# A change to a kernel

A Trainium2 kernel in raw Bass. Each change is traced through the code before it is run; then its result is given, and at the end why.

## The inputs

From the reference program:

~~~python
D_MODEL = 1024
BATCH = 1
SEQ = 1024
DEPTH = 1
DEC_BATCH = 1
DEC_SEQ = 512
PAST_LEN = 128
HEAD_DIM = 64
NA_HEADS = 8
WG_HEADS = 8
WG_KV_HEADS = 2
WG_GROUP = WG_HEADS // WG_KV_HEADS
NA_WIDTH = NA_HEADS * HEAD_DIM
WG_WIDTH = WG_HEADS * HEAD_DIM
WG_KV_WIDTH = WG_KV_HEADS * HEAD_DIM
MIX_WIDTH = NA_WIDTH + WG_WIDTH
IN_WIDTH = 3 * NA_WIDTH + WG_WIDTH + 2 * WG_KV_WIDTH
D_FF = -(-8 * D_MODEL // (3 * 256)) * 256
GRID_W = 64
NA_WIN_ROWS = 8
NA_WIN_COLS = 16
N_META = 16
WINDOW = 128
BLOCK = 128
T5_BUCKETS = 32
T5_MAX_DIST = 128
EPS = 1e-6
NEG_INF = -1e30
SPLITS = (NA_WIDTH, 2 * NA_WIDTH, 3 * NA_WIDTH, 3 * NA_WIDTH + WG_WIDTH,
          3 * NA_WIDTH + WG_WIDTH + WG_KV_WIDTH)
kernel_name = "hybrid_na_swa_encoder"
_drawn_inputs = setup_inputs
def setup_inputs(seed: int = 0) -> dict:
    key = jax.random.key(seed)
    ks = jax.random.split(key, 20)
    f32 = jnp.float32
    def nrm(k, shape, scale):
        return jax.random.normal(k, shape, f32) * scale
    def gain(k, shape):
        return 1.0 + 0.02 * jax.random.normal(k, shape, f32)
    return {
        "x_prompt": nrm(ks[0], (BATCH, SEQ, D_MODEL), 1.0),
        "x_sample": nrm(ks[1], (DEC_BATCH, DEC_SEQ, D_MODEL), 1.0),
        "meta_tokens": nrm(ks[2], (N_META, D_MODEL), 1.0),
        "t5_table": nrm(ks[3], (T5_BUCKETS, WG_HEADS), 0.1),
        "norm1_g": gain(ks[4], (DEPTH, D_MODEL)),
        "w_in": nrm(ks[5], (DEPTH, D_MODEL, IN_WIDTH), D_MODEL ** -0.5),
        "qn_a_g": gain(ks[6], (DEPTH, HEAD_DIM)),
        "kn_a_g": gain(ks[7], (DEPTH, HEAD_DIM)),
        "rpb_a": nrm(ks[8], (DEPTH, NA_HEADS, 2 * NA_WIN_ROWS - 1, 2 * NA_WIN_COLS - 1), 0.1),
        "qn_b_g": gain(ks[9], (DEPTH, HEAD_DIM)),
        "kn_b_g": gain(ks[10], (DEPTH, HEAD_DIM)),
        "sink_b": nrm(ks[11], (DEPTH, WG_HEADS), 0.5),
        "outn_a_g": gain(ks[12], (DEPTH, NA_WIDTH)),
        "outn_b_g": gain(ks[13], (DEPTH, WG_WIDTH)),
        "w_out": nrm(ks[14], (DEPTH, MIX_WIDTH, D_MODEL), MIX_WIDTH ** -0.5),
        "norm2_g": gain(ks[15], (DEPTH, D_MODEL)),
        "w_gate": nrm(ks[16], (DEPTH, D_MODEL, D_FF), D_MODEL ** -0.5),
        "w_up": nrm(ks[17], (DEPTH, D_MODEL, D_FF), D_MODEL ** -0.5),
        "w_down": nrm(ks[18], (DEPTH, D_FF, D_MODEL), D_FF ** -0.5),
    }
def setup_inputs(seed=0):
    import zlib
    import numpy as np
    out = dict(_drawn_inputs(seed))
    spreads = {}
    factors = {'qn_a_g': 4.822,
     'kn_a_g': 5.285,
     'qn_b_g': 4.968,
     'kn_b_g': 4.933,
     'sink_b': 8.0,
     'outn_a_g': 15.765,
     'outn_b_g': 15.586,
     'norm2_g': 5.117,
     't5_table': 3.443,
     'rpb_a': 3.094}
    for name, (base, spread) in spreads.items():
        noise = np.random.default_rng([zlib.crc32(name.encode()), seed]).standard_normal(out[name].shape)
        drawn = base * np.exp(spread * noise) if base else spread * noise
        out[name] = __import__('jax').numpy.asarray(drawn.astype(out[name].dtype))
    for name, factor in factors.items():
        out[name] = (out[name] * factor).astype(out[name].dtype)
    return out
~~~

## The kernel

This version passes the check below. Parts that the changes do not touch are left out, as marked.

~~~python
from contextlib import ExitStack
import numpy as np
import concourse.bass as bass
from concourse import mybir
F32 = mybir.dt.float32
F32R = mybir.dt.float32r
ALU = mybir.AluOpType
ACT = mybir.ActivationFunctionType
P = 128
D = 1024
KT = D // P
SEG = 512
NSEG = 3
NA = 8
HD = 64
META = 16
# ... lines 17 to 21 left out
WIN = 384
MK = META + 2
KEYS = MK + WIN
# ... lines 25 to 33 left out
REL_M = 271
# ... lines 35 to 45 left out
def hybrid_encoder_layer(nc, x_prompt, x_sample, meta_tokens, t5_table, norm1_g, w_in, qn_a_g, kn_a_g,
# ... lines 47 to 57 left out
        return nc.alloc_sbuf_tensor_at(name, list(shape), dtype, offset=BASE + offset)
    class Region:
        def __init__(self, offset):
            self.offset = offset
        def __call__(self, name, shape, dtype=F32):
            t = at(name, shape, dtype, self.offset)
            size = 4
            for s in shape[1:]:
                size *= s
            self.offset += -(-size // 32) * 32
            return t
# ... lines 69 to 115 left out
    s2 = Region(qm_at[2])
    qs = {"prompt": [[s2(f"qs_p{i}{j}", [P, 2 * SEG], F32R) for j in "hl"] for i in range(2)]}
    s2 = Region(v_at + 4 * 640 * 4)
    qs["sample"] = [[s2(f"qs_s{i}{j}", [P, SEG], F32R) for j in "hl"] for i in range(2)]
    bias = [s(f"bias{i}", [P, 3, KEYS]) for i in range(2)]
    bias_rows = s("bias_rows", [P, 3, WIN])
    mask_a = s("mask_a", [P, 3, WIN])
    logit = s("logit", [P, 4, KEYS])
# ... lines 124 to 130 left out
    rinv = s("rinv", [P, 2, 8])
    s = Region(qm_at[2] + KT * SEG * 4)
    woh, wol = s("woh", [P, KT, D], F32R), s("wol", [P, KT, D], F32R)
    woraw = [s(f"woraw{i}", [P, D]) for i in range(2)]
    msh = [s(f"msh{i}", [P, KT, P], F32R) for i in range(2)]
    msl = [s(f"msl{i}", [P, KT, P], F32R) for i in range(2)]
    junk2 = s("junk2", [P, D])
    osq = s("osq", [P, KT, P])
    osum = [s(f"osum{i}", [P, 2, P]) for i in range(2)]
    y_at = END - BASE - 12 * D * 4
    y_at -= y_at % 32
    assert s.offset <= y_at
    y = at("y", [P, 12, D], F32, y_at)
    s = Region(small)
    h2h, h2l = s("h2h", [P, KT, NSEG * SEG], F32R), s("h2l", [P, KT, NSEG * SEG], F32R)
    ffn_at = s.offset
    xn = [s(f"xn{i}", [P, D]) for i in range(2)]
    g2 = s("g2", [P, D])
    s = Region(ffn_at)
    graw, uraw, draw = (s(n, [P, KT, P]) for n in ("graw", "uraw", "draw"))
    gh, gl, uh, ul, dh, dl = (s(n, [P, KT, P], F32R) for n in ("gh", "gl", "uh", "ul", "dh", "dl"))
    act_f = s("act_f", [P, NSEG * SEG])
    acth, actl = s("acth", [P, NSEG * SEG], F32R), s("actl", [P, NSEG * SEG], F32R)
    assert s.offset <= y_at
    line_a_dram = nc.dram_tensor("line_a_dram", [6, NA, LEN_A], F32, kind="Internal").ap()
    line_b_dram = nc.dram_tensor("line_b_dram", [3, NA, LEN_B], F32, kind="Internal").ap()
    table_a = nc.dram_tensor("table_a", [2, 3, NA, P, WIN], F32, kind="Internal").ap()
    table_b = nc.dram_tensor("table_b", [3, NA, P, KEYS], F32, kind="Internal").ap()
    with ExitStack() as ctx:
        bank = [ctx.enter_context(nc.psum_tensor(f"bank{i}", [P, 512], F32)) for i in range(8)]
        def sem(name):
# ... lines 162 to 168 stand in the diff
        line_mm = sem("line_mm")
        line_sum = sem("line_sum")
        line_out = sem("line_out")
# ... lines 172 to 203 left out
        scored = sem("scored")
        maxed = sem("maxed")
        expd = sem("expd")
        p_turned = sem("p_turned")
        p_hi = sem("p_hi")
        p_lo = sem("p_lo")
        pv_done = sem("pv_done")
        m_turned = sem("m_turned")
        m_hi = sem("m_hi")
        m_lo = sem("m_lo")
        vm_ready = sem("vm_ready")
# ... lines 215 to 220 stand in the diff
        bias_full = sem("bias_full")
        wo_scaled = sem("wo_scaled")
        o_sq = sem("o_sq")
# ... lines 224 to 248 left out
        gate_lo = sem("gate_lo")
        up_hi = sem("up_hi")
        up_lo = sem("up_lo")
        down_hi = sem("down_hi")
        down_lo = sem("down_lo")
        gate_mm = sem("gate_mm")
        up_mm = sem("up_mm")
        down_mm = sem("down_mm")
        silu_done = sem("silu_done")
        act_done = sem("act_done")
        act_hi = sem("act_hi")
        act_lo = sem("act_lo")
        y_add = sem("y_add")
        stored = sem("stored")
        def wait(eng, s, v):
            if not isinstance(v, int) or v > 0:
                eng.wait_ge(s, v)
        def waits_apart(eng, *waits):
            for s, v in waits:
                wait(eng, s, v)
            eng.sem_inc(passed[eng.engine], 1)
# ... lines 270 to 272 left out
        def product(pe, out, lhs, rhs, start, stop):
            pe.matmul(out, lhs[0], rhs[0], start=start, stop=False, skip_group_check=True)
            pe.matmul(out, lhs[0], rhs[1], start=False, stop=False, skip_group_check=True)
            return pe.matmul(out, lhs[1], rhs[0], start=False, stop=stop, skip_group_check=True)
# ... lines 277 to 317 left out
        def v_dests(g, kind, i):
# ... lines 319 to 327 left out
            for b, p0, rows, t0 in parts:
                src = b[0:rows, :].rearrange("p (t f) -> p t f", f=P)
                dst = [v[p0:p0 + rows, t0:t0 + 4, bass.ds(c, P)] for v in (vh, vl)]
# ... lines 331 to 350 left out
        class Att:
# ... lines 352 to 359 left out
            def tile(self, p, hh, t):
                return TILE0[self.a] + (2 * p + hh) * self.nt + t
            def head(self, p, hh):
                return 8 * self.a + 2 * p + hh
            def staged(self, p, hh):
                return 10 * self.a + 2 * p + hh
            def q_parts(self, p, hh):
                rows = slice(64 * hh, 64 * hh + 64)
                out = []
                for j, g in enumerate(SEGS[self.seq]):
                    chunk = p + (0 if self.group == "A" else 4)
                    src = qm[rows, g, bass.ds(chunk, 1), :]
                    if self.group == "B":
                        src = src.rearrange("p o c -> p (o c)")
                        dst = [q[rows, j * SEG:(j + 1) * SEG] for q in self.qs[hh]]
                    else:
                        src = src.rearrange("p o (r t c) -> p (o t) r c", t=self.nt, c=self.cols)
                        dst = [q[rows, :].rearrange("p (t r c) -> p t r c", t=self.nt,
# ... lines 378 to 407 left out
            def o_parts(self, p, hh):
# ... lines 409 to 411 left out
                for half in range(self.nt // 4):
# ... lines 413 to 418 left out
                    for j, g in enumerate(SEGS[self.seq]):
                        dst = qm[rows, g, chunk, :].rearrange("p o (r t c) -> p (o t) r c", r=8, c=self.cols)
                        out.append((o[:, :, 8 * j:8 * j + 8, :], dst[:, 4 * half:4 * half + 4]))
                return out
            def v_of(self, p, hh):
                col = (p * 2 + hh) * HD if self.group == "A" else (p // 2) * HD + 512
                return [v[:, 0:self.nt, bass.ds(col, HD)] for v in (vh, vl)]
            def v_stage(self, hh):
                first = 4 * hh if self.seq == "sample" else 0
                return [v[:, first:first + self.nt, :] for v in (vsh, vsl)]
            def bias_load(self, p, hh):
# ... lines 430 to 432 left out
                src = table_a[0 if self.seq == "prompt" else 1]
# ... lines 434 to 436 left out
        def steps(eng, at_, step):
            def body(p, before):
                for hh in range(2):
                    for t in range(at_.nt):
                        step(p, hh, t, True, hh == 1 or before)
# ... lines 442 to 446 left out
        def back(at_, p, hh, t, lag, now, before):
            if t >= lag:
                return (p, hh, t - lag) if now else None
            if not before:
# ... lines 451 to 454 left out
        def mix_tile(i, slot):
            flat = qm[:, :, :, :].rearrange("p g k c -> p g (k c)")
            seg = flat[:, bass.ds(i // 2, 1), :].rearrange("p o (k c) -> p (o k) c", k=KT)
            return seg[:, :, bass.ds((i % 2) * 2 * P + slot * P, P)]
        def wrapped(p):
            return p % 4
        blk = ctx.enter_context(nc.Block())
        @blk.sync
        def _(sp):
            with nc.allow_non_contiguous_dma("bias rows of 31 and per-head gains"):
                sp.dma_start(ident[:, :], c_ident).then_inc(const_in, 16)
                sp.dma_start(head_mean[:, :], c_head_mean).then_inc(const_in, 16)
# ... lines 467 to 480 left out
                for q, seq in enumerate(("prompt", "sample")):
                    R, W = GEO[seq]
                    nt = NT[seq]
                    for k in range(3):
                        t = (0, 1, nt - 1)[k]
                        shift = (base_of_tile(t, nt) - t) * W
                        if seq == "sample":
# ... lines 488 to 492 left out
                        dst = line_a[row:row + 8, off:off + 15 * 3 * W]
                        dst = dst.rearrange("p (a b) -> p a b", b=3 * W)[:, :, 0:n]
                        sp.dma_start(dst, rpb_a[0, :, :, c0 + 15:c0 + 15 + n]).then_inc(line_in, 16)
# ... lines 496 to 499 left out
                for k in range(3):
                    m0 = P if k == 0 else 0
                    b0 = REL_M + (256, 128, 0)[k]
                    sp.dma_start(line_b_dram[k, :, 0:LEN_BM], line_b[:, m0:m0 + LEN_BM]).then_inc(line_out, 16)
                    sp.dma_start(line_b_dram[k, :, LEN_BM:LEN_BM + 511], line_b[:, b0:b0 + 511]).then_inc(line_out, 16)
                sp.wait_ge(line_out, 16 * 7)
            phase_end(sp, END_OF["setup"])
            def norm_loads(g):
                sp.dma_start(g1[g][:, :], norm1_g.broadcast_to((P, D))).then_inc(g_in, 16)
                for m, rows, _, src in norm_tiles(g):
                    wait(sp, turned, 2 * (m - 3) + 2)
                    sp.dma_start(xt[g][m % 3][0:rows, :], src).then_inc(x_in[m % 3], 16)
                phase_end(sp, END_OF[f"norm{g}"])
            def lay_out_a(q):
                R, W = GEO["prompt" if q == 0 else "sample"]
                for c in range(W):
                    src = line_a_dram[3 * q, 0:1, PAD_A + (R - 1) * 3 * W - c:][0]
                    src = bass.AP(src.tensor, src.offset, [[LEN_A, 3 * NA], [-3 * W, R], [1, WIN]])
                    dst = table_a[q].rearrange("k h (r c) j -> (k h) r c j", c=W)[:, :, c, :]
                    sp.dma_start(dst, src).then_inc(table_out, 16)
            def lay_out_b():
                for k0, n, off in ((0, MK, P - 1), (MK, WIN, LEN_BM + P - 1)):
                    src = line_b_dram[0, 0:1, off:][0]
                    src = bass.AP(src.tensor, src.offset, [[LEN_B, 3 * NA], [-1, P], [1, n]])
                    dst = table_b[:, :, :, k0:k0 + n].rearrange("k h p c -> (k h) p c")
                    sp.dma_start(dst, src).then_inc(table_out, 16)
# ... lines 526 to 540 left out
            def attention_loads(a):
                A = Att(a)
                if A.group == "A":
                    sp.dma_start(mask_a[:, :, :], c_mask_a[0 if A.seq == "prompt" else 1]).then_inc(att_const, 16)
                sp.wait_ge(table_out, 16 * (8 + 2 if a < 2 else 8 + 2 + 16))
                def load(p, hh):
                    dst, src = A.bias_load(p, hh)
                    sp.dma_start(dst, src).then_inc(bias_in[hh], 16)
# ... lines 549 to 578 left out
            sp.dma_start(y[:, 0:8, :], x_of["prompt"].rearrange("(t p) d -> p t d", p=P)).then_inc(y_in, 16)
            for k in range(KT):
                wait(sp, wo_lo, k - 1)
# ... lines 582 to 584 left out
            sp.dma_start(g2[:, :], norm2_g.broadcast_to((P, D))).then_inc(g2_in, 16)
# ... lines 586 to 588 left out
            def ffn_loads(f, first):
                for dst, src, s_in, s_free in ((graw, gate_cols[:, :, bass.ds(f * P, P)], gate_in, gate_lo),
# ... lines 591 to 593 left out
                    sp.dma_start(dst[:, :, :], src).then_inc(s_in, 16)
# ... lines 595 to 601 left out
            for t in range(12):
                sp.wait_ge(y_add, 24 * (NF - 1) + 2 * t + 2)
# ... lines 604 to 607 left out
        def _(pool):
# ... lines 609 to 622 left out
            def attention(a):
# ... lines 624 to 627 left out
                def stage(p, hh):
                    waits_apart(pool, (q_hi, A.staged(p, hh) + 1))
# ... lines 630 to 633 left out
                def masks(p, hh):
# ... lines 635 to 637 left out
                    for k in range(3):
                        b_, r_, m_ = (x.rearrange(order, k=3, c=A.cols) for x, order in (
                            (bias[hh][:, k, MK:KEYS], "p (k r c) -> p k r c"),
                            (bias_rows[:, k, :], "p (r k c) -> p k r c"),
                            (mask_a[:, k, :], "p (k r c) -> p k r c")))
                        op = pool.tensor_tensor(b_, r_, m_, ALU.add)
                    op.then_inc(bias_ready, 1)
                for hh in range(2):
                    stage(0, hh)
                for hh in range(2):
                    masks(0, hh)
# ... lines 649 to 666 stand in the diff
                            masks(p, 1)
                        if hh == 1:
                            masks(p + 1, 0)
                    if now and t == nt - 1:
                        h = A.head(p, hh)
                        waits_apart(pool, (o_done, h))
                        col = (p * 2 + hh) * HD if A.group == "A" else (p // 2) * HD + 512
                        for src, dst in ((vmh, bdh), (vml, bdl)):
                            v = f32(src[:, bass.ds(col, HD)]).rearrange("p (o d) -> p o d", o=1)
                            own = block[:, 0:nt].rearrange("p (t o) -> p t o", o=1)
                            op = pool.tensor_tensor(
                                dst[:, 0:nt * HD].rearrange("p (t d) -> p t d", d=HD),
                                v.broadcast_to((P, nt, HD)), own.broadcast_to((P, nt, HD)), ALU.mult)
                        op.then_inc(vm_ready, 1)
                        if hh == 1:
                            pool.wait_ge(vm_ready, h + 1)
# ... lines 683 to 699 left out
            with pool.Fori(0, 6) as i:
                for slot in range(2):
                    waits_apart(pool, (ms_hi, i * 2 + slot + 1))
# ... lines 703 to 714 left out
        def _(act):
            phase_end(act, END_OF["setup"])
            def norm(g):
# ... lines 718 to 724 left out
                for k, (m, rows, c0, _) in enumerate(tiles):
# ... lines 726 to 729 left out
                    act.activation(rms[0:rows, m:m + 1], ssq[0:rows, m:m + 1], ACT.Sqrt, bias=eps[0:rows, :],
                                   scale=1.0 / D).then_inc(rms_done, 1)
# ... lines 732 to 735 left out
            def weight_hi(g, it, slot, free):
# ... lines 737 to 739 left out
                act.activation(wh[slot][:, :, :], wraw[slot][:, :, :], ACT.Copy).then_inc(w_hi, 1)
            def project(g):
# ... lines 742 to 744 left out
                def body(it, kind, i):
                    normed_slots = (0, 1) if kind == "q" else (0,)
                    j0 = normed_number(g, kind, 0, i)
                    for slot in range(2):
# ... lines 749 to 756 left out
                        else:
                            act.wait_ge(v_turned, v_number(g, kind, i))
                            src, dst = us[0][2][:, 0:SEG], raw[1][:, 0:SEG]
                            if kind == "kv":
                                W = 16 if g == 2 else 8
                                src = src.rearrange("p (r t c) -> p t r c", r=8, c=W)
                                dst = dst.rearrange("p (t r c) -> p t r c", r=8, c=W)
                            op = act.activation(dst, src, ACT.Copy)
                            if g == 0:
                                src = us[1][2][:, 0:META].rearrange("p (o c) -> p o c", o=1)
                                op = act.activation(vtm[:, :].rearrange("p (o c) -> p o c", o=8),
                                                    src.broadcast_to((P, 8, META)), ACT.Copy)
# ... lines 769 to 778 left out
                    if kind != "q":
                        act.wait_ge(v_turned, v_number(g, kind, i) + 1)
                        for src, hi, _ in v_dests(g, kind, i):
                            op = act.activation(hi, src, ACT.Copy)
                        if g == 0:
                            c = 4 * P if kind == "kvb" else i * P
                            op = act.activation(vmh[:, bass.ds(c, P)], bank[5][:, 0:P], ACT.Copy)
                        op.then_inc(v_hi, 1)
                        act.wait_ge(normed, j0 + 1)
                        for x, hi, _, _ in k_parts(g, kind, i):
                            op = act.activation(hi, x, ACT.Copy)
                        op.then_inc(k_hi, 1)
                pairs(act, body)
                phase_end(act, END_OF[f"proj{g}"])
            def attention(a):
                A = Att(a)
# ... lines 795 to 802 stand in the diff
                for hh in range(2):
                    stage(0, hh, True)
                def step(p, hh, t, now, before):
                    if now:
                        n = A.tile(p, hh, t)
                        act.wait_ge(maxed, n + 1)
                        x = logit[:, t % 4, :]
                        act.activation(x, x, ACT.Exp, bias=negm[:, hh, t:t + 1], scale=-1.0,
                                       accum_out=lsum[:, hh, t:t + 1]).then_inc(expd, 1)
                    b = back(A, p, hh, t, 2, now, before)
                    if b:
                        m = A.tile(*b)
                        act.wait_ge(p_turned, m + 1)
                        if t == 2 and before:
                            act.wait_ge(m_turned, A.head(*head_before(p, hh)) + 1)
                        last_block = base_of_tile(b[2], nt) + 2
                        ago = 1 if A.seq == "prompt" else 2
                        wait(act, pv_done, m - b[2] + last_block - ago * nt + 1)
                        act.activation(A.pt_out(b[1], b[2])[0],
                                       bank[2 + b[2] % 2][:, 0:WIN].rearrange("p (k c) -> p k c", c=P), ACT.Copy
                                       ).then_inc(p_hi, 1)
                    if t == 2 and before:
                        h = A.head(*head_before(p, hh))
                        act.wait_ge(m_turned, h + 1)
                        rows = META * nt
# ... lines 828 to 837 stand in the diff
                        stage(p + 1, 1)
                steps(act, A, step)
                phase_end(act, END_OF[f"att{a}"])
# ... lines 841 to 849 left out
            for k in range(KT):
                act.wait_ge(wo_in[k % 2], 16 * (k // 2 + 1))
                act.activation(woraw[k % 2][:, :], woraw[k % 2][:, :], ACT.Copy,
                               scale=out_gain[:, k:k + 1]).then_inc(wo_scaled, 1)
                act.wait_ge(wo_scaled, k + 1)
                act.activation(woh[:, k, :], woraw[k % 2][:, :], ACT.Copy).then_inc(wo_hi, 1)
            def mix_hi(i, slot, first=False):
                if not first:
                    act.wait_ge(mix_mm, (i - 1) * 4 + slot * 2 + 2)
                act.activation(msh[slot][:, :, :], mix_tile(i, slot), ACT.Copy).then_inc(ms_hi, 1)
# ... lines 860 to 886 left out
            act.activation(rms[:, 0:12], ssq[:, 0:12], ACT.Sqrt, bias=eps[:, :], scale=1.0 / D).then_inc(y_root, 1)
# ... lines 888 to 896 left out
            def split_hi(rw, hi, s_in, s_mm, used, f, s_hi):
                act.wait_ge(s_in, (f + 1) * 16)
                if used is not None:
                    act.wait_ge(s_mm, used)
                act.activation(hi[:, :, :], rw[:, :, :], ACT.Copy).then_inc(s_hi, 1)
            split_hi(graw, gh, gate_in, gate_mm, None, 0, gate_hi)
            def ffn(f, first, last):
                split_hi(uraw, uh, up_in, up_mm, None if first else f * 3, f, up_hi)
                for u in range(3):
                    act.wait_ge(gate_mm, f * 3 + u + 1)
                    if not first:
                        act.wait_ge(act_lo, (f - 1) * 3 + u + 1)
                    act.activation(act_f[:, u * SEG:(u + 1) * SEG], bank[u][:, :], ACT.Silu
                                   ).then_inc(silu_done, 1)
# ... lines 911 to 913 left out
                for u in range(3):
                    act.wait_ge(act_done, f * 3 + u + 1)
# ... lines 916 to 924 left out
        def _(dve):
# ... lines 926 to 938 left out
            def norm(g):
# ... lines 940 to 947 left out
                for k, (m, rows, c0, _) in enumerate(tiles):
# ... lines 949 to 952 left out
                    dve.scalar_tensor_tensor(out=x, in0=x, scalar=rms[0:rows, m:m + 1], in1=g1[g][0:rows, :],
                                             op0=ALU.mult, op1=ALU.mult).then_inc(xn_done, 1)
# ... lines 955 to 994 left out
            def attention(a):
                A = Att(a)
                nt = A.nt
                if A.group == "A":
# ... lines 999 to 1002 left out
                    for hh in range(2):
                        dve.memset(bias[hh][:, :, 0:META], 0.0)
                        op = dve.memset(bias[hh][:, :, META:MK], MASKED)
                    op.then_inc(b_zero, 1)
                    dve.wait_ge(b_zero, a // 2 + 1)
                def biases(p, hh):
                    if A.group == "B":
                        dve.wait_ge(bias_in[hh], bias_count(a, p, hh))
                        col = sink[:, bass.ds(p * 2 + hh, 1)].rearrange("p (k o) -> p k o", k=1)
                        dve.tensor_copy(bias[hh][:, :, META:META + 1], col.broadcast_to((P, 3, 1)))
                        dve.memset(bias[hh][:, :, META + 1:MK], MASKED).then_inc(bias_full, 1)
# ... lines 1014 to 1023 stand in the diff
                    q = A.qs[hh][0]
                    dve.tensor_copy(q[other, :], q[own, :]).then_inc(q_dup, 1)
                for hh in range(2):
                    double_q(0, hh)
                def step(p, hh, t, now, before):
                    b = back(A, p, hh, t, 1, now, before)
# ... lines 1030 to 1046 stand in the diff
                        dve.tensor_tensor(pml[0:rows, :], bank[2][0:rows, WIN:WIN + P], f32(pmh[0:rows, :]),
                                          ALU.subtract).then_inc(m_lo, 1)
                    b = back(A, p, hh, t, 3, now, before)
                    if b:
                        dve.wait_ge(p_hi, A.tile(*b) + 1)
# ... lines 1052 to 1065 stand in the diff
                norm(g)
                project(g)
            for a in (0, 1):
                attention(a)
# ... lines 1070 to 1073 left out
            for k in range(0, KT, 2):
                wait(dve, wo_lo, k)
# ... lines 1076 to 1079 left out
            with dve.Fori(0, 6) as i:
                for slot in range(2):
                    dve.wait_ge(o_sq, i * 2 + slot + 1)
                    dve.tensor_reduce(osum[slot][:, :, :], osq[:, :, :].rearrange("p (g k) c -> p g c k", g=2),
                                      mybir.AxisListType.X, ALU.add).then_inc(o_sum, 1)
# ... lines 1085 to 1087 left out
                    for half in range(2):
                        dve.wait_ge(mix_mm, i * 4 + slot * 2 + half + 1)
                        yt = y[:, bass.ds(i * 2 + slot, 1), half * 512:half * 512 + 512]
                        yt = yt.rearrange("p o c -> p (o c)")
                        for group in range(2):
                            if group:
                                dve.wait_ge(mix_part, i * 4 + slot * 2 + half + 1)
# ... lines 1095 to 1102 left out
            def evac2(i, slot):
                for b in range(2):
                    dve.wait_ge(turned2_hi, i * 4 + slot * 2 + b + 1)
                    src = bank[2 * slot + b][:, :].rearrange("p (k c) -> p k c", c=P)
# ... lines 1107 to 1109 left out
            def normed2(i, slot, first):
# ... lines 1111 to 1113 left out
                dve.scalar_tensor_tensor(out=xn[slot][:, :],
                                         in0=y[:, bass.ds(tile_, 1), :].rearrange("p o c -> p (o c)"),
                                         scalar=rms[:, bass.ds(tile_, 1)], in1=g2[:, :],
                                         op0=ALU.mult, op1=ALU.mult).then_inc(xn2_done, 1)
# ... lines 1118 to 1124 left out
                evac2(5, slot)
            phase_end(dve, END_OF["mnorm"])
            def add_down(f):
                for t in range(12):
                    for half in range(2):
                        dve.wait_ge(down_mm, f * 24 + 2 * t + half + 1)
                        yt = y[:, t, half * 512:half * 512 + 512]
                        dve.tensor_tensor(yt, bank[6 + half][:, :], yt, ALU.add).then_inc(y_add, 1)
            def ffn(f, first):
                if not first:
                    add_down(f - 1)
                for u in range(3):
                    dve.wait_ge(up_mm, f * 3 + u + 1)
                    dve.wait_ge(silu_done, f * 3 + u + 1)
                    a_ = act_f[:, u * SEG:(u + 1) * SEG]
                    dve.tensor_tensor(a_, bank[3 + u][:, :], a_, ALU.mult).then_inc(act_done, 1)
                for u in range(3):
                    dve.wait_ge(act_hi, f * 3 + u + 1)
                    c = slice(u * SEG, (u + 1) * SEG)
                    dve.tensor_tensor(actl[:, c], act_f[:, c], f32(acth[:, c]), ALU.subtract).then_inc(act_lo, 1)
            ffn(0, True)
            with dve.Fori(1, NF) as f:
                ffn(f, False)
            add_down(NF - 1)
        @blk.tensor
        def _(pe):
            pe.wait_ge(const_in, 16 * 14)
            pe.wait_ge(line_in, 16 * 9)
            for k, c0 in enumerate(range(0, LEN_T5, 512)):
                n = min(512, LEN_T5 - c0)
                pe.matmul(bank[k][0:NA, 0:n], t5_sb[:, :], bucket[:, c0:c0 + n], start=True, stop=True
                          ).then_inc(line_mm, 1)
            phase_end(pe, END_OF["setup"])
            def norm(g):
                for m, rows, _, _ in norm_tiles(g):
                    pe.wait_ge(xn_done, m + 1)
                    for b in range(2):
                        wait(pe, turned_lo, 2 * (m - 2) + b + 1)
                        for k in range(4):
                            c = (4 * b + k) * P
                            op = pe.transpose(bank[2 * (m % 2) + b][:, k * rows:(k + 1) * rows],
# ... lines 1166 to 1168 left out
            def project(g):
                sq, rt = sq_of[g // 2], rt_of[g // 2]
                def body(it, kind, i):
# ... lines 1172 to 1180 left out
                    for slot in range(2):
# ... lines 1182 to 1192 left out
                        else:
                            v = v_number(g, kind, i)
                            waits_apart(pe, (v_copied, v + 1), (v_lo, v))
# ... lines 1196 to 1203 left out
            def attention(a):
# ... lines 1205 to 1207 left out
                def step(p, hh, t, now, before):
                    if now:
# ... lines 1210 to 1213 left out
                        wait(pe, maxed, n - 1)
                        S = bank[t % 2]
                        win, met = A.k_window(p, hh, t)
                        for j in range(2):
                            q = A.qs[hh][j][:, t * P:(t + 1) * P]
                            pe.matmul(S[:, MK:KEYS], q, win, start=(j == 0), stop=False, skip_group_check=True)
                            op = pe.matmul(S[:, 0:MK], q, met, start=False, stop=(j == 1), skip_group_check=True)
                        op.then_inc(scored, 1)
                    b = back(A, p, hh, t, 2, now, before)
                    if b:
                        m = A.tile(*b)
                        pe.wait_ge(scaled, m + 1)
                        wait(pe, p_lo, m - 1)
                        for c in range(3):
                            op = pe.transpose(bank[2 + b[2] % 2][:, c * P:(c + 1) * P],
                                              logit[:, b[2] % 4, MK + c * P:MK + (c + 1) * P], ident[:, :])
                        op.then_inc(p_turned, 1)
                    rows = META * nt
                    if t == 2 and before:
                        hp = head_before(p, hh)
# ... lines 1234 to 1240 stand in the diff
                    if b:
                        blocks = [x for x in range(nt) if A.tiles_of_block(x)[-1] == b[2]]
                        v = A.v_stage(b[1])
                        for x in blocks:
                            pe.wait_ge(p_lo, A.tile(*b) + 1)
                            if x == 0:
                                pe.wait_ge(v_staged, A.head(b[0], b[1]) + 1)
                                wait(pe, o_out, A.head(b[0], b[1]) - 1)
                            for half, pt, o in A.pv_parts(b[1], x):
                                op = product(pe, o, (v[0][:, x, :], v[1][:, x, :]), pt,
                                             (x, half) in ((0, 0), (3, 1)), False)
                            op.then_inc(pv_done, 1)
# ... lines 1253 to 1260 stand in the diff
                            op = product(pe, o, bd, (pmh[0:rows, :], pml[0:rows, :]), False, x % 4 == 3)
                        op.then_inc(o_done, 1)
                steps(pe, A, step)
# ... lines 1264 to 1274 left out
            def mix(i, first):
                for slot in range(2):
                    pe.wait_ge(ms_lo, i * 2 + slot + 1)
                    for half in range(2):
                        c = slice(half * 512, half * 512 + 512)
                        if not (first and slot == 0):
                            pe.wait_ge(mix_add, i * 4 + slot * 2 + half - 1)
                        for k in range(KT):
                            op = product(pe, bank[2 * half + k // 4][:, :],
# ... lines 1284 to 1286 left out
                        if half == 0:
# ... lines 1288 to 1290 left out
                            for group in range(2):
                                op = pe.matmul(bank[6][:, group:group + 1], osum[slot][:, group, :],
# ... lines 1293 to 1299 left out
            def turn2(i, first):
                for slot in range(2):
                    pe.wait_ge(xn2_done, i * 2 + slot + 1)
                    for b in range(2):
                        if not first:
                            pe.wait_ge(turned2_lo, (i - 1) * 4 + slot * 2 + b + 1)
                        for k in range(4):
                            c = (4 * b + k) * P
                            op = pe.transpose(bank[2 * slot + b][:, k * P:(k + 1) * P], xn[slot][:, c:c + P],
# ... lines 1309 to 1313 left out
            phase_end(pe, END_OF["mnorm"])
            def gate_or_up(f, first, w, b0, s_lo, s_mm, s_read):
                pe.wait_ge(s_lo, f + 1)
                for u in range(3):
                    if not first:
                        pe.wait_ge(s_read, (f - 1) * 3 + u + 1)
                    c = slice(u * SEG, (u + 1) * SEG)
                    for k in range(KT):
                        op = product(pe, bank[b0 + u][:, :], (w[0][:, k, :], w[1][:, k, :]),
                                     (h2h[:, k, c], h2l[:, k, c]), k == 0, k == KT - 1)
                    op.then_inc(s_mm, 1)
            def down(f, first):
                pe.wait_ge(down_lo, f + 1)
                pe.wait_ge(act_lo, f * 3 + 3)
                for t in range(12):
                    for half in range(2):
                        if t or not first:
                            pe.wait_ge(y_add, f * 24 + 2 * t + half - 1)
                        w = [x[:, 4 * half:4 * half + 4, :].rearrange("p k c -> p (k c)") for x in (dh, dl)]
                        product(pe, bank[6 + half][:, :], (acth[:, t * P:(t + 1) * P], actl[:, t * P:(t + 1) * P]),
                                w, True, True).then_inc(down_mm, 1)
            def ffn(f, first, second):
                gate_or_up(f, first, (gh, gl), 0, gate_lo, gate_mm, silu_done)
                if not first:
                    down(f - 1, second)
                gate_or_up(f, first, (uh, ul), 3, up_lo, up_mm, act_done)
            ffn(0, True, False)
            ffn(1, False, True)
            with pe.Fori(2, NF) as f:
                ffn(f, False, False)
            down(NF - 1, False)
def shape_constants():
    ident = np.eye(P, dtype=np.float32)
    head = np.arange(P) // HD
    head_mean = (head[:, None] == head[None, :]).astype(np.float32) / np.float32(HD)
    block = (np.arange(P)[:, None] // META == np.arange(NA)[None, :]).astype(np.float32)
    mask = np.full((2, P, 3, WIN), MASKED, np.float32)
    for q, seq in enumerate(("prompt", "sample")):
        R, W = GEO[seq]
        nt = NT[seq]
# ... lines 1354 to 1394 left out
~~~

## The check

Each version is built for the chip and then run in the instruction-level simulator with its race detector on. The run must end, and the outputs must be finite and agree with the reference within bounds. A version can fail by a data race, a semaphore race, a deadlock, NaN or inf, wrong values, a read of memory that it has not written, or a refusal by the build. The simulator fills memory that was never written with NaN and refuses most reads of bytes that still belong to an earlier tile.

## Change 1, to the kernel above

~~~diff
--- before.py
+++ after.py
@@ -162,7 +162,8 @@
             return ctx.enter_context(nc.semaphore(name))
         phase_done = sem("phase_done")
         passed = {e.engine: sem(f"passed_{n}") for e, n in
-                  ((nc.vector, "vector"), (nc.gpsimd, "gpsimd"), (nc.tensor, "tensor"))}
+                  ((nc.vector, "vector"), (nc.gpsimd, "gpsimd"), (nc.tensor, "tensor"),
+                   (nc.scalar, "scalar"))}
         const_in = sem("const_in")
         line_in = sem("line_in")
         line_zero = sem("line_zero")
@@ -215,6 +216,7 @@
         o_done = sem("o_done")
         inv_done = sem("inv_done")
         scaled = sem("scaled")
+        meta_kept = sem("meta_kept")
         o_out = sem("o_out")
         v_staged = sem("v_staged")
         q_dup = sem("q_dup")
@@ -649,18 +651,16 @@
                 def step(p, hh, t, now, before):
                     b = back(A, p, hh, t, 1, now, before)
                     if b:
-                        m, h = A.tile(*b), A.head(b[0], b[1])
+                        m = A.tile(*b)
                         if b[2] == 0:
-                            waits_apart(pool, (inv_done, m + 1), (m_turned, h - 1))
+                            waits_apart(pool, (inv_done, m + 1), (m_turned, A.head(b[0], b[1]) - 1))
                         else:
                             waits_apart(pool, (inv_done, m + 1))
-                        by = rinv[:, b[1], b[2]:b[2] + 1]
                         pool.tensor_scalar(pmeta[:, b[1], b[2] * META:(b[2] + 1) * META],
-                                           logit[:, b[2] % 4, 0:META], by, None, ALU.mult)
-                        x = logit[:, b[2] % 4, MK:KEYS]
-                        pool.tensor_scalar(x, x, by, None, ALU.mult).then_inc(scaled, 1)
+                                           logit[:, b[2] % 4, 0:META], rinv[:, b[1], b[2]:b[2] + 1], None,
+                                           ALU.mult).then_inc(meta_kept, 1)
                     if now and t == 2 and hh == 1:
-                        pool.wait_ge(scaled, m + 1)
+                        pool.wait_ge(meta_kept, m + 1)
                         stage(p + 1, 0)
                     if now and t == nt - 2:
                         if hh == 0 and before:
@@ -795,8 +795,7 @@
                 nt = A.nt
                 def stage(p, hh, first=False):
                     if not first:
-                        act.wait_ge(scored, A.tile(p - 1, hh, nt - 1) + 1)
-                        act.wait_ge(o_out, A.head(p - 1, 0))
+                        waits_apart(act, (scored, A.tile(p - 1, hh, nt - 1) + 1), (o_out, A.head(p - 1, 0)))
                     for src, hi, _ in A.q_parts(wrapped(p), hh):
                         op = act.activation(hi, src, ACT.Copy)
                     op.then_inc(q_hi, 1)
@@ -828,10 +827,16 @@
                         act.activation(pmh[0:rows, :], bank[2][0:rows, WIN:WIN + P], ACT.Copy).then_inc(m_hi, 1)
                     if t == A.last and before:
                         hp = head_before(p, hh)
-                        act.wait_ge(o_done, A.head(*hp) + 1)
+                        waits_apart(act, (o_done, A.head(*hp) + 1))
                         for src, dst in A.o_parts(*hp):
                             op = act.activation(dst, src, ACT.Copy)
                         op.then_inc(o_out, 1)
+                    if now and t == 3:
+                        h = A.tile(p, hh, 0)
+                        waits_apart(act, (pv_done, h if A.seq == "prompt" else h - nt))
+                        for dst, src in zip(A.v_stage(hh), A.v_of(p, hh)):
+                            op = act.activation(dst, src, ACT.Copy)
+                        op.then_inc(v_staged, 1)
                     if now and t == 2 and hh == 1:
                         stage(p + 1, 0)
                     if now and t == nt - 1 and hh == 1:
@@ -1014,10 +1019,6 @@
                         dve.wait_ge(bias_full, 8 * (a // 2) + p * 2 + hh + 1)
                     else:
                         dve.wait_ge(bias_ready, 9 * (a // 2) + p * 2 + hh + 1)
-                def stage_v(p, hh):
-                    for dst, src in zip(A.v_stage(hh), A.v_of(p, hh)):
-                        op = dve.tensor_copy(dst, src)
-                    op.then_inc(v_staged, 1)
                 def double_q(p, hh):
                     dve.wait_ge(q_hi, A.staged(p, hh) + 1)
                     own, other = (slice(64 * e, 64 * e + 64) for e in (hh, 1 - hh))
@@ -1030,17 +1031,21 @@
                     if b:
                         m = A.tile(*b)
                         dve.wait_ge(expd, m + 1)
-                        wait(dve, scaled, m - 2 * nt + 1)
                         dve.reciprocal(rinv[:, b[1], b[2]:b[2] + 1], lsum[:, b[1], b[2]:b[2] + 1]
                                        ).then_inc(inv_done, 1)
                     if now:
                         n = A.tile(p, hh, t)
                         if t == 0:
                             biases(p, hh)
-                        waits_apart(dve, (scored, n + 1), (p_turned, n - 3), (scaled, n - 3))
+                        waits_apart(dve, (scored, n + 1), (p_turned, n - 3), (meta_kept, n - 3))
                         dve.tensor_tensor_reduce(logit[:, t % 4, :], bank[t % 2][:, 0:KEYS],
                                                  bias[hh][:, kind_of_tile(t, nt), :], -1.0, 3e38,
                                                  ALU.add, ALU.min, negm[:, hh, t:t + 1]).then_inc(maxed, 1)
+                    if b:
+                        dve.wait_ge(inv_done, m + 1)
+                        x = logit[:, b[2] % 4, MK:KEYS]
+                        dve.tensor_scalar(x, x, rinv[:, b[1], b[2]:b[2] + 1], None, ALU.mult
+                                          ).then_inc(scaled, 1)
                     if t == 3 and before:
                         rows = META * nt
                         dve.wait_ge(m_hi, A.head(*head_before(p, hh)) + 1)
@@ -1052,14 +1057,10 @@
                         hi, lo = A.pt_out(b[1], b[2])
                         dve.tensor_tensor(lo, bank[2 + b[2] % 2][:, 0:WIN].rearrange("p (k c) -> p k c", c=P),
                                           f32(hi), ALU.subtract).then_inc(p_lo, 1)
-                    if now and t == 3:
-                        h = A.tile(p, hh, 0)
-                        wait(dve, pv_done, h if A.seq == "prompt" else h - nt)
-                        stage_v(p, hh)
                     if now and hh == 1 and t == 3:
                         double_q(p + 1, 0)
-                    if now and hh == 1 and t == nt - 1:
-                        double_q(p + 1, 1)
+                    if now and hh == 0 and t == 0 and before:
+                        double_q(p, 1)
                 steps(dve, A, step)
                 phase_end(dve, END_OF[f"att{a}"])
             for g in (0, 1):
@@ -1234,7 +1235,7 @@
                         h = A.head(*hp)
                         if not now:
                             pe.wait_ge(p_lo, A.tile(hp[0], hp[1], nt - 2) + 1)
-                        waits_apart(pe, (scaled, A.tile(hp[0], hp[1], nt - 1) + 1), (m_lo, h))
+                        waits_apart(pe, (meta_kept, A.tile(hp[0], hp[1], nt - 1) + 1), (m_lo, h))
                         pe.transpose(bank[2][0:rows, WIN:WIN + P], pmeta[:, hp[1], 0:rows], ident[:, :]
                                      ).then_inc(m_turned, 1)
                     b = back(A, p, hh, t, 4, now, before)
@@ -1253,8 +1254,7 @@
                     if t == A.add_meta and before:
                         hp = head_before(p, hh)
                         h = A.head(*hp)
-                        pe.wait_ge(m_lo, h + 1)
-                        pe.wait_ge(vm_ready, h + 1)
+                        waits_apart(pe, (m_lo, h + 1), (vm_ready, h + 1))
                         for x in range(nt):
                             bd = [y_[0:rows, x * HD:(x + 1) * HD] for y_ in (bdh, bdl)]
                             o = bank[4 + 2 * hp[1] + x // 4][0:HD, (x % 4) * P:(x % 4 + 1) * P]
~~~

### Trace

1. Hunks in diff order, no judgement.
 - `passed` gains `nc.scalar`, semaphore `passed_scalar`.
 - New semaphore `meta_kept`.
 - Pool `step`: the in-place scaling of `logit[..., MK:KEYS]` is dropped. Only the `pmeta` write remains and increments `meta_kept`, and the wait before `stage(p + 1, 0)` now uses `meta_kept`.
 - ACT `stage`: two waits become `waits_apart`.
 - ACT `step`: the `o_done` wait becomes `waits_apart`. At `t == 3`, V staging into `vsh`/`vsl` is added, incrementing `v_staged`.
 - DVE: `stage_v` is removed. The wait on `scaled` before the reciprocal is removed. The reduce waits on `meta_kept`. The scaling of the window part, incrementing `scaled`, is added. The `v_staged` block is removed. `double_q(p + 1, 1)` at `hh == 1, t == nt - 1` becomes `double_q(p, 1)` at `hh == 0, t == 0 and before`.
 - PE: the meta transpose waits on `meta_kept`, and the meta product uses `waits_apart`.

2. New semaphores. `waits_apart(act, ...)` ends in `eng.sem_inc(passed[eng.engine], 1)`, so ACT needs a key, and the first hunk supplies it. The semaphores printed are below the 256 on the core, of which some are reserved. Closed.

3. Split of the scaling. Does Pool read bytes that DVE writes? Pool reads `logit[:, slot, 0:META]`, and DVE writes `logit[:, slot, MK:KEYS]` with MK = 18. They are disjoint. Both read `rinv` after `inv_done >= m + 1`. DVE has its own `dve.wait_ge(inv_done, m + 1)` between the reciprocal and the scaling. That is needed, because the Trainium skill page on VectorE says the DRAIN does not make a same-engine read-after-write safe. The Exp that wrote the slot is ordered by `expd >= m + 1`. Operands are SBUF fp32 with a [P,1] scalar, legal on VectorE. Closed.

4. Reuse of a logit slot. Tile n overwrites the slot of tile n-4. The reduce waits for `p_turned >= n - 3` (PE has read tile n-4, which itself needed its `scaled`) and `meta_kept >= n - 3` (Pool has read its meta columns). These three users are covered.

5. Removed wait on `scaled, m - 2 * nt + 1`. The reciprocal for m rewrites `rinv[:, hh, t]`, last used by tile m-2nt. In the preceding step the reduce for n = m waited for `meta_kept >= m - 3`. With nt = 8 the old need is m-15, and with nt = 4 it is m-7; both are below m-3. DVE's own read of that entry is complete too, since `p_turned >= m - 3` follows `scaled`. Closed by the reduce's waits.

6. `pmeta`. Pool writes head h's slot at `b[2] == 0` after `m_turned >= h - 1`, so head h-2 has been transposed. PE transposes after `meta_kept` reaches tile nt-1 plus one, and Pool now increments on that very write. Closed.

7. Liveness of the pipeline. PE step n turns tile n-2 and needs `scaled >= n - 1`, which DVE gives at its step n-1. DVE at n-1 needs `scored >= n` from PE step n-1 and `p_turned >= n - 4` from PE step n-3. No cycle. Inside DVE's step, the reduce comes before the scaling of tile n-1; the reduce needs only `scored n+1`, and PE scores before its turn in that step. Closed.

8. V staging on ACT. For prompt, head h at t = 3 waits for `pv_done >= h*nt` (relative to the start). The previous head's last blocks are multiplied at PE step t = 3 (lag 4). They need `p_lo` of tile nt-1, done at DVE step t = 2 (lag 3), from `p_hi` at ACT step t = 1 (lag 2). PE step 3 also turns tile 1, whose `scaled` comes at DVE step 2. None of these needs ACT past t = 3. PE first reads the staged V of this head only with lag 4, after `v_staged`. For sample, the two halves `first = 4 * hh` allow `h - nt`, and PE reads in the next head's steps. The copies go F32R to F32R by ACT.Copy, with values already in that format. One increment per head remains. Closed.

9. Moved `double_q`. Is q data ready? ACT's `stage(p + 1, 1)` comes at `hh == 1, t == nt - 1`, and DVE waits for `q_hi >= A.staged(p, 1) + 1` inside the next pair's first step. That is satisfiable. Order inside one attention is (0,0), (0,1), (1,0), (1,1), (2,0) and so on, as before. For p = 1, PE's step (1,0,0) needs count 3, and (1,1) needs 4, given at DVE (1,0,0). Within attention 0 this is fine.

10. Count of `q_dup` per attention.
 - Before: 2 initial, then `double_q(p + 1, 0)` and `double_q(p + 1, 1)` for p = 0..3, total 10.
 - After: 2 initial, 4 from `double_q(p + 1, 0)`, and `double_q(p, 1)` for p = 1, 2, 3 only. At p = 0, hh = 0, `before` is false.
 Total 9. Could the drain after the loop supply the tenth? The rest of `steps` is left out, but the new condition requires `now`. For it to fire a fourth time, a real head of pair 4 would have to run, whereas NA = 8 gives four pairs and `head` is `8 * self.a + 2 * p + hh`. So 9 stands.

11. Does the numbering follow? `def staged` still returns `10 * self.a + 2 * p + hh`, and ACT still stages 10 times, so `q_hi` agrees with it. The bias counter, by contrast, uses `9 * (a // 2)`, matching its 2 + 4 + 3 masks. The PE wait on `q_dup` lies in left-out lines, which the diff does not touch. A wait that was sufficient over 10 increments per attention must ask at least 10a + 2p + hh + 1 for head (p, hh).

12. Attention a = 1 by hand. On entry `q_dup` = 9. The initial `double_q(0, 0)` and `double_q(0, 1)` bring it to 11. PE head (0,0) asks 11 and proceeds. PE head (0,1), t = 0, asks 12. DVE's next increment is `double_q(1, 0)` at hh = 1, t = 3. To reach it, DVE must pass the reduce of (0,1,0), which waits for `scored >= n + 1` of exactly the tile that PE has not scored. PE waits for DVE and DVE waits for PE. The new `double_q(p, 1)` at p = 0 is excluded by `before`. The cycle holds on every schedule.

13. Remaining hunks. The ACT and PE `waits_apart` forms keep the same values. Pool's `meta_kept` wait before `stage` still follows its last operation. Nothing there fails earlier.

14. Weighing. Attention 0 runs through, since all data orders in steps 3 to 9 close. The shortage of one `q_dup` increment first bites in attention 1 at head (0,1). The only reservation is that the PE wait line itself is unprinted; its base of 10 is inferred from `staged` and the former count. The forecast is a hang.

Verdict before the run: it deadlocks (chance of passing: 9 in 100).

### Result

The version deadlocked.

~~~text
DeadlockException: Deadlock detected!
simulate(): machine quiescent with 7 timeline(s) still parked — deadlock:
  Core 0: PE waits for DVE, DVE waits for PE.
  The program has branches, so an instruction said to be still to come may never run.
  Core 0: PE is stuck at I-8016 (EventSemaphore, just before kernel.py:1220): q_dup (Sem164) is 11 and must be >= 12. DVE I-5043 (TensorCopy, kernel.py:1026) would add 1, but comes 28 instructions after I-5000, where DVE is stuck; 12 more instructions would add to it.
  Core 0: DVE is stuck at I-5000 (EventSemaphore, just before kernel.py:1041): scored (Sem147) is 72 and must be >= 73. PE I-8020 (Matmult, kernel.py:1221) would add 1, but comes 4 instructions after I-8016, where PE is stuck; 55 more instructions would add to it.
  Core 0: SP is stuck at I-10989 (FusedRegOps, just before kernel.py:550): maxed (Sem148) is 72 and must be >= 80. DVE I-11330 (ISA, kernel.py:1041) would add 1, but comes 3 instructions after I-5000, where DVE is stuck; 55 more instructions would add to it.
  Core 0: PL is stuck at I-1112 (EventSemaphore, just before kernel.py:659): inv_done (Sem159) is 72 and must be >= 73. DVE I-5008 (Reciprocal, kernel.py:1034) would add 1, but comes 6 instructions after I-5000, where DVE is stuck; 55 more instructions would add to it.
  Core 0: ACT is stuck at I-2721 (Activation, kernel.py:809): maxed (Sem148) is 72 and must be >= 73. DVE I-11330 (ISA, kernel.py:1041) would add 1, but comes 3 instructions after I-5000, where DVE is stuck; 55 more instructions would add to it.
~~~

## Trying a fix

Steps 10 to 12 found this fault. `q_dup (Sem164) is 11` is the 9 increments of attention 0 plus the two initial ones of attention 1; PE's 12 is `10 * 1 + 1 + 1` for head (0,1). DVE's own line, `scored` 72 against 73, closes the cycle. A repair can supply the tenth increment.

~~~diff
--- before.py
+++ after.py
@@ -1063,4 +1063,5 @@
                         double_q(p, 1)
                 steps(dve, A, step)
+                double_q(4, 1)
                 phase_end(dve, END_OF[f"att{a}"])
             for g in (0, 1):
~~~

`double_q(4, 1)` after `steps` restores ten `q_dup` increments per attention and keeps the later place of the move. Its `q_hi` wait asks 10a + 10, which ACT's `stage(p + 1, 1)` supplies at p = 3 once the last tile is scored, so no cycle arises. The copy is now DVE's last operation, so its order before later writes rests on the unprinted `phase_end`, likely a drain. The sample attentions, never reached so far, could still hide a second fault. Chance of passing: 85 in 100.

The patched version passed the check.

The run confirms that the tenth increment is enough: all attentions pass the check, though the patched version was not run on a chip. The patch cures the fault and keeps the moved call for pairs 1 to 3. Its copy after the loop is extra only against change 1, since the kernel before made the same copy in the last pair's trip. It fills pair 4's wrapped staging. Lowering the base 10 in `staged` instead would mean rebasing the `q_hi` waits and stagings too. The forecast's drain in `phase_end` is a guess at left-out lines.

## Why change 1 failed

The rule comes from the code and the message: a wait numbered from a fixed base per attention needs the earlier attentions together to have added that base once for each of them. The old `double_q(p + 1, 1)` ran in each real pair's own trip, so the last pair supplied the tenth. A chip would hang as well: the hang page of the Trainium skill names an unsatisfiable set of semaphore waits as a usual cause.

The trace in hindsight. The forecast was right. Step 10 decided it with the recount, and step 12 placed the stop where the message reports it. Step 7 says that the reduce "needs only `scored n+1`", but its line also waits for `p_turned` and `meta_kept` >= n - 3. Those waits concern tile n - 4 and close no cycle. Steps 10 and 11 rested on left-out lines: the rest of `steps` and the PE wait on `q_dup`. The message settles the second. The failing run ended inside attention 1, so it tested nothing of the sample attentions. The patched version ran them and passed, which agrees with the closures in steps 3 to 9 as a whole, though no hunk was tested alone. Step 8's "F32R to F32R" also rests on buffer declarations that are not printed.

To carry over. When a software-pipelined staging call moves from the end of one loop trip to the start of the next, recount its increments over prologue, loop and drain. Compare that total with the per-phase base used by the waits, and trace the first waits of the second phase.
